# A change to a kernel

A Trainium2 kernel in raw Bass. Each change is traced through the code before it is run; then its result is given, and at the end why.

## The inputs

From the reference program:

~~~python
D_MODEL = 1024
BATCH = 1
SEQ = 512
DEPTH = 2
CHUNK = 64
N_MIXERS = 2
N_A = (DEPTH + 1) // 2
N_B = DEPTH // 2
D_RNN = D_MODEL
RG_BLOCKS = 4
RG_BW = D_RNN // RG_BLOCKS
CONV_W = 4
RG_C = 8.0
SB_HEADS = 16
SB_HEAD_DIM = D_MODEL // SB_HEADS
Q_BLOCK = 128
D_FF = int(math.ceil(8 * D_MODEL / 3 / 256) * 256)
RMS_EPS = 1e-6
DEPTH_2 = 1
GRID_W = 64
HEAD_DIM = 64
NA_HEADS = 8
NA_KH_MAX = 8
NA_KW = 16
NA_QBLK = 16
NA_BAND = 2 * NA_KW
NA_W = NA_HEADS * HEAD_DIM
GQA_HEADS = 8
GQA_KV_HEADS = 2
GQA_QBLK = 128
ROPE_THETA = 10000.0
GQA_Q_W = GQA_HEADS * HEAD_DIM
GQA_KV_W = GQA_KV_HEADS * HEAD_DIM
MEM_TOKENS = 256
MEM_HEADS = 4
MEM_HEAD_DIM = 128
MEM_W = MEM_HEADS * MEM_HEAD_DIM
N_BRANCH = 3
BRANCH_WIDTH = 512
GATE_W = N_BRANCH * D_MODEL
IN_W = 3 * NA_W + GQA_Q_W + 2 * GQA_KV_W + MEM_W + GATE_W
N_EXPERTS = 16
EC_CAPACITY_FACTOR = 2
D_FF_EXPERT = 1024
LN_EPS = 1e-5
DN_ALPHA = (2 * DEPTH_2) ** 0.25
DN_BETA = (8 * DEPTH_2) ** -0.25
NEG_INF = -1e30
def setup_inputs(seed=0):
    out = dict(first_inputs(seed))
    for name, value in second_inputs(seed + 1).items():
        if name != "x":
            out[name + "_2"] = value
    return out
def setup_inputs(seed=0):
    import zlib
    import numpy as np
    out = dict(_drawn_inputs(seed))
    spreads = {}
    factors = {'norm_mix_g': 2.92,
     'a_b_r': 8.0,
     'a_b_i': 8.0,
     'b_gate_2': 8.0,
     'na_rpb_2': 29.273,
     'gqa_q_gain_2': 8.0,
     'gqa_k_gain_2': 8.0,
     'ln2_b_2': 2.75}
    for name, (base, spread) in spreads.items():
        noise = np.random.default_rng([zlib.crc32(name.encode()), seed]).standard_normal(out[name].shape)
        drawn = base * np.exp(spread * noise) if base else spread * noise
        out[name] = __import__('jax').numpy.asarray(drawn.astype(out[name].dtype))
    for name, factor in factors.items():
        out[name] = (out[name] * factor).astype(out[name].dtype)
    return out
~~~

## The kernel

This version passes the check below. Parts that the changes do not touch are left out, as marked.

~~~python
import math
from collections import namedtuple
from contextlib import ExitStack
import numpy as np
import concourse.bass as bass
from concourse import mybir
F = mybir.dt.float32
R = mybir.dt.float32r
B16 = mybir.dt.bfloat16
ALU = mybir.AluOpType
ACT = mybir.ActivationFunctionType
AX = mybir.AxisListType
T = 512
D = 1024
DC = 8
FF = 2816
FH = 11
ALPHA = 2.0 ** 0.25
RMS_EPS = 1e-6
LN_EPS = 1e-5
NRAW = 6
NSPL = 3
AHEAD = 2
NE = 16
CAP = 64
# ... lines 26 to 32 stand in the diff
               ("lam", 8), ("bg", 24), ("qg", 1), ("kg", 1), ("l1g", 8), ("l1b", 8), ("l2g", 8),
               ("l2b", 8), ("eps", 2)):
    VEC[_n] = _at
    _at += _w
NVEC = _at
CST = {}
_at = 0
for _n, _w in (("ident", 128), ("ones", 128), ("bones", 128), ("anti", 128), ("tri", 128), ("nmask", 128),
               ("swap", 128), ("cos", 512), ("sin", 512), ("mask", 768), ("iota", 64)):
# ... lines 42 to 51 left out
    def did(self, *event):
        self.n += self.step
        self.at[event] = self.n
        return self.sem, self.step
# ... lines 56 to 60 left out
Part = namedtuple("Part", "u first tiles ends")
class Order:
    def __init__(self):
        self.steps, self.units, self.groups = [], [], {}
        self.bank, self.before = {}, {}
        self.free, self.freed = list(range(8)), {}
    def add(self, *step):
        self.steps.append(step)
    def claim(self, *key):
        b = self.free.pop(0)
        self.bank[key], self.before[key] = b, self.freed.get(b)
    def release(self, key, signal, *event):
        b = self.bank[key]
        assert b not in self.free
        self.freed[b] = (signal, event)
        self.free.append(b)
    def only(self, *which):
        self.free = list(which)
    def unit(self, name, idx, tiles):
        self.units.append((name, idx, tiles))
        return len(self.units) - 1
    def group(self, key, units, rhs, fresh=False, n=T, k0=0):
        parts = [u if isinstance(u, Part) else Part(self.unit(*u), 0, u[2], True) for u in units]
        self.groups[key] = Group(parts, sum(p.tiles for p in parts), n, rhs, fresh, k0)
        self.claim(*key)
    def tiles(self, key, k0, k1):
        g, k = self.groups[key], 0
        for p in g.units:
            a, b = max(k, k0), min(k + p.tiles, k1)
            if a < b:
                if a == k and p.first == 0:
                    self.add("split", p.u + AHEAD)
                self.add("mm", key, a, b)
            k += p.tiles
    def lin(self, key, units, rhs, fresh=False, n=T, k0=0):
        self.group(key, units, rhs, fresh, n, k0)
        self.tiles(key, 0, self.groups[key].total)
    def lin_steps(self, key, units, rhs, done, fresh=False, n=T, size=4):
        self.group(key, units, rhs, fresh, n)
        total = self.groups[key].total
        for k in range(0, total, size):
            self.tiles(key, k, min(k + size, total))
            if k + size >= total:
                done()
            yield
    def last(self, key):
        return "g", *key
def step(gen, n=1):
    for _ in range(n):
        if gen is not None:
            next(gen, None)
def finish(gen):
    for _ in gen:
# ... lines 114 to 124 stand in the diff
        o.add("split", u + AHEAD)
        for p in range(2):
            for w in range(2):
                o.claim("ri", n, p, w)
        o.add("gates", n, u)
        for p in range(2):
            for w in range(2):
                o.release(("ri", n, p, w), "gate", "ri", n, p, w)
    def scan_a(n):
        for p in range(2):
            o.lin(("gt", 2 * n + p), [("win", (2 * n + p,), 8)], "h")
            o.add("gelu_in", n, p)
            o.release(("gt", 2 * n + p), "scaled", "gt", 2 * n + p)
# ... lines 138 to 154 stand in the diff
        if n > 0:
            o.add("scan", n - 1)
# ... lines 157 to 169 stand in the diff
    o.release(("rs", n), "root", "rs", n)
def add_x(o, key, c, mul=1.0):
    o.add("add_x", key, c, mul)
    o.release(key, "xup", *key)
def ffn_order(o, layer, norm):
    for half in range(2):
        for f in range(FH):
            i = half * FH + f
            o.lin(("g", layer, i), [("wg", (layer, i), 8)], "h", fresh=i == 0)
            if i == 0:
                rest(o, norm - 1)
            o.lin(("u", layer, i), [("wu", (layer, i), 8)], "h")
            o.add("swiglu", layer, half, f)
            o.release(("g", layer, i), "scaled", "g", layer, i)
            o.release(("u", layer, i), "scaled", "u", layer, i)
# ... lines 185 to 192 left out
def sb_order(o):
    def project():
# ... lines 195 to 207 left out
        for c in range(0, DC, 2):
            def done(c=c):
                add_x(o, ("out", 1, c), c)
            work = o.lin_steps(("out", 1, c), [("wbo", (c, slice(None), slice(0, DC - 1)), DC - 1)], "o", done,
                               fresh=c == 0, size=2)
# ... lines 213 to 248 left out
        o.freed[b] = ("soft", ("t", DC - 1, b // 3))
    o.only(0, 1, 2, 3, 4, 5, 6, 7)
    for c in range(DC):
        key = ("out", 1, c)
# ... lines 253 to 262 left out
def mixer2_order(o):
# ... lines 264 to 277 left out
        o.bank[key], o.before[key] = b, obank[b]
# ... lines 279 to 284 left out
    def gate(g, d, size=4):
        def done():
            o.add("gate2", g, d)
            o.release(("gate", g, d), "scaled", "gate", g, d)
        gates.add((g, d))
        yield from o.lin_steps(("gate", g, d), [("w2", (22 + 8 * g + d,), 8)], "h", done, size=size)
# ... lines 291 to 491 left out
        o.freed[b] = obank[b]
# ... lines 493 to 507 left out
def experts_order(o, us):
# ... lines 509 to 518 left out
    def turned(tb):
# ... lines 520 to 650 left out
def program(nc, I, OUT, plan, stop=None):
    o = whole_order()
    S = {}
    with ExitStack() as ctx:
        def sb(name, shape, dt=F, cx=None):
            return (cx or ctx).enter_context(nc.sbuf_tensor(name, shape, dt))
        def signal(name, step=1):
            S[name] = Signal(ctx.enter_context(nc.semaphore("s_" + name)), plan[name] if plan is not None else None, step)
            return S[name]
        PS = ctx.enter_context(nc.psum_tensor("PS", [128, 8, 512], F))
        X = sb("X", [128, DC, T])
        V = sb("V", [128, NVEC])
# ... lines 663 to 667 left out
        SM = sb("SM", [128, 16])
        LB = sb("LB", [128, 16])
        dense = ExitStack()
        RS = sb("RS", [128, T], F, dense)
        ST = sb("ST", [128, T], F, dense)
        SQ = sb("SQ", [128, 2, T], F, dense)
        SA = sb("SA", [128, T], F, dense)
        HH = sb("HH", [128, DC, T], R, dense)
        HL = sb("HL", [128, DC, T], R, dense)
        RAW = [sb(f"RAW{i}", [128, 1024], F, dense) for i in range(NRAW)]
        WH = [sb(f"WH{i}", [128, 1024], R, dense) for i in range(NSPL)]
# ... lines 679 to 684 stand in the diff
        XC = [sb(f"XC{i}", [128, T], F, ph) for i in range(4)]
        XCH = [sb(f"XCH{i}", [128, T], R, ph) for i in range(4)]
# ... lines 687 to 692 stand in the diff
        for l in range(2):
            ph = ExitStack()
            MH[l] = sb(f"MH{l}", [128, FH, T], R, ph)
            ML[l] = sb(f"ML{l}", [128, FH, T], R, ph)
            G1[l] = sb(f"G1{l}", [128, 2, T], F, ph)
            S1[l] = sb(f"S1{l}", [128, 2, T], F, ph)
            U1[l] = sb(f"U1{l}", [128, 2, T], F, ph)
            ph.close()
        ph = ExitStack()
        OH = sb("OH", [128, DC, T], R, ph)
        OL = sb("OL", [128, DC, T], R, ph)
# ... lines 704 to 713 left out
        pa = ExitStack()
# ... lines 715 to 730 left out
        NV, BI = [None] * 2, [None] * 2
# ... lines 732 to 747 left out
        pa = ExitStack()
# ... lines 749 to 753 left out
        pa = ExitStack()
# ... lines 755 to 761 left out
        pa = ExitStack()
# ... lines 763 to 770 left out
        pa = ExitStack()
# ... lines 772 to 775 left out
        GT[1] = sb("GT1", [128, T], R, px)
        SL = early + late + once
# ... lines 778 to 780 left out
        SD = sb("SD", [128, 3, 4], F, px)
        GA = sb("GA", [128, 8], F, px)
        T8 = sb("T8", [16, 8], F, px)
        IR = sb("IR", [128, 128], R, px)
        px.close()
        d_vec, d_cst, d_out = signal("d_vec", 16), signal("d_cst", 16), signal("d_out", 16)
        d_x = [signal(f"d_x{i}", 16) for i in range(4)]
        d_raw = [signal(f"d_raw{i}", 16) for i in range(NRAW)]
        d_mem = signal("d_mem", 16)
        d_bias = [signal(f"d_bias{i}", 16) for i in range(2)]
        d_slot = [signal(f"d_slot{i}", 16) for i in range(NRING + 2)]
# ... lines 792 to 799 stand in the diff
            return V[:, VEC[n] + i:VEC[n] + i + 1]
        def cst(n, a=0, w=128):
            return C[:, CST[n] + a:CST[n] + a + w]
        ident, ones, bones, anti = cst("ident"), cst("ones"), cst("bones"), cst("anti")
        MF = AT[:, :, :].rearrange("p a (b n) -> p (a b) n", n=256)
        MMH = YP[1][:, 0, :, :].rearrange("p a (b n) -> p (a b) n", n=256)
        MML = YP[1][:, 1, :, :].rearrange("p a (b n) -> p (a b) n", n=256)
        NQ = [AT[:, 2 - 2 * i:4 - 2 * i, :] for i in range(2)]
        KG, VG = AT[:, 0, :], AT[:, 1, :]
# ... lines 809 to 811 left out
        units, nu = o.units, len(o.units)
        def rows(tb, h):
            return X[:, 4 * h:4 * h + 4, 128 * tb:128 * tb + 128]
        def bank(*key):
            return PS[:, o.bank[key], :]
# ... lines 817 to 820 left out
        def window(cb, t):
            return t.rearrange("p (r w) -> p r w", r=8)[:, :, BAND[cb]:BAND[cb] + 32]
        def heads_bank(h):
            return PS[:, 3 * h:3 * h + 3, :].rearrange("p a b -> p (a b)")
        def freed(*key):
            name, event = o.before[key]
            return S[name](*event)
        def slot(i):
            if i in (NEARLY, NEARLY + 1):
                return NRING + i - NEARLY
            return (i if i < NEARLY else i - 2) % NRING
        loads = []
        for i in range(8):
            for k in range(8):
                for e2 in range(2):
                    loads.append((I["wgu"][2 * i + e2, 128 * k:128 * k + 128, :], False))
            for k in range(4):
# ... lines 838 to 851 stand in the diff
                    e.wait_ge(*lin(*o.last(("br", 0, DC - 1))))
                elif i == 7:
                    e.wait_ge(*lo("g", DC - 1))
                elif i == NEARLY:
                    e.wait_ge(*lin("mix", 3))
                if i >= NRING + 2:
                    before = i - NRING - 2 if i < NEARLY + NRING + 2 else i - NRING
                    e.wait_ge(*ex("w", before // 2))
                dst = SL[j][:, :].rearrange("p (a n) -> p a n", a=2) if two else SL[j][:, :]
                e.dma_start(dst, src).then_inc(*d_slot[j].did(i))
            for c in range(DC):
                e.wait_ge(*(lnx("out", c) if c % 2 == 0 else ln("out", c)))
# ... lines 864 to 876 stand in the diff
                    for p in range(2):
                        e.wait_ge(*gate("ri", n, p, 1))
                        e.tensor_tensor(RI[p][:, 1, :], RI[p][:, 1, :], XC[2 * (n % 2) + p][:, :], ALU.mult).then_inc(
                            *pool.did("ix", n, p))
                elif kind == "scan":
                    n, = a
                    for p in range(2):
                        u = TA[p][:, 2, :]
                        e.wait_ge(*gate("mult", n, p))
                        e.wait_ge(*pool("ix", n, p))
                        e.tensor_tensor(u, u, RI[p][:, 1, :], ALU.mult).then_inc(*pool.did("u", n, p))
                elif kind == "m2_consts":
                    e.wait_ge(*xup("d", 1, 1, DC - 1))
                    e.dma_start(MF, I["mem"]).then_inc(*d_mem.did())
                elif kind == "na_bias":
# ... lines 892 to 898 left out
                    for p in range(2):
                        for r in range(8):
                            src = bass.AP(I["rpb"].tensor, (2 * c + p) * 465 + 31 * r, [[1, 16], [31, 8], [1, 48]])
                            dst = BI[c % 2][16 * r:16 * r + 16, p, :].rearrange("i (a w) -> i a w", a=8)
                            e.dma_start(dst, src).then_inc(*d_bias[c % 2].did(c, p, r))
                elif kind == "na_mask":
                    c, cb = a
                    f = BAND[cb] - 16 * cb + 16
                    if c:
                        e.wait_ge(*tr("nt", c - 1, cb))
                    elif cb == 1:
                        e.wait_ge(*att("go", 3, 3))
                    if cb == 0:
                        e.wait_ge(*gated("mask", 1))
# ... lines 913 to 924 left out
                elif kind == "branch" and a[0] == 1:
                    _, d = a
                    e.wait_ge(*gated("br", 1, d))
                    e.tensor_tensor(ACC[:, d, :], ACC[:, d, :], GX[:, d % 2, :], ALU.add).then_inc(*acc.did(1, d))
        def pool_norm(e, n, c):
            e.wait_ge(*sq(n, c))
            if c == 0:
                e.tensor_copy(SA[:, :], SQ[:, 0, :]).then_inc(*sa.did(n, 0))
            else:
                e.wait_ge(*sa(n, c - 1))
                e.tensor_tensor(SA[:, :], SA[:, :], SQ[:, c % 2, :], ALU.add).then_inc(*sa.did(n, c))
        def x_ready(e, n, c):
# ... lines 937 to 943 stand in the diff
            e.wait_ge(*d_raw[u % NRAW](u))
            if u >= NSPL:
                e.wait_ge(*lin("u", u - NSPL))
            e.activation(WH[u % NSPL][:, 0:n], RAW[u % NRAW][:, 0:n], ACT.Copy).then_inc(*whs.did("u", u))
        def act_softmax(e, key, P, Sc, k, scale, free):
            if free is not None:
                e.wait_ge(*free)
            e.wait_ge(*smax("m", *key))
            e.activation(P, Sc, ACT.Exp, bias=SM[:, 4 * k + 1:4 * k + 2], scale=scale,
                         accum_out=SM[:, 4 * k + 2:4 * k + 3]).then_inc(*prob.did(*key))
        def act_turn(e, key, dst, n):
            e.wait_ge(*tr(*key))
            e.activation(dst, bank(*key)[:, 0:128 * n].rearrange("p (j q) -> p j q", j=n), ACT.Copy).then_inc(
                *turn.did(*key))
        def act_program(e):
            for i in range(4):
                e.dma_start(X[:, 2 * i:2 * i + 2, :], I["x"][:, 2 * i:2 * i + 2, :]).then_inc(*d_x[i].did())
            e.dma_start(C[:, :], I["cst"]).then_inc(*d_cst.did("c"))
            e.dma_start(WRT[:, :, :], I["wrt"]).then_inc(*d_cst.did())
# ... lines 963 to 976 stand in the diff
                    n, = a
                    if n == 0:
                        e.wait_ge(*d_vec())
                    e.wait_ge(*red("rs", n))
                    e.activation(ST[:, :], bank("rs", n), ACT.Sqrt, bias=vec("eps", 0), scale=1.0 / D).then_inc(
# ... lines 982 to 999 stand in the diff
                        for w in range(2):
                            e.wait_ge(*lin("ri", n, p, w))
                            if n:
                                e.wait_ge(*pool("u", n - 1, p))
                            e.activation(RI[p][:, w, :], bank("ri", n, p, w), ACT.Sigmoid,
                                         bias=vec(("br", "bi")[w], 2 * n + p)).then_inc(*gate.did("ri", n, p, w))
                    for p in range(2):
                        c = 2 * n + p
                        if n:
                            e.wait_ge(*lo("y", c - 2))
                        else:
                            e.wait_ge(*conv("lam"))
                        e.wait_ge(*gate("ri", n, p, 0))
                        e.activation(TA[p][:, 0, :], RI[p][:, 0, :], ACT.Exp, scale=LC[:, c:c + 1]).then_inc(
                            *gate.did("a", n, p))
                        e.activation(TA[p][:, 1, :], RI[p][:, 0, :], ACT.Tanh, scale=LC[:, 8 + c:9 + c]).then_inc(
                            *gate.did("t", n, p))
                        e.wait_ge(*gate("a", n, p))
                        e.activation(TA[p][:, 2, :], TA[p][:, 0, :], ACT.Square).then_inc(*gate.did("q", n, p))
                elif kind == "decay":
                    n, = a
                    for p in range(2):
                        e.wait_ge(*conv("max", n, p))
                        e.activation(TA[p][:, 2, :], TA[p][:, 2, :], ACT.Sqrt).then_inc(*gate.did("mult", n, p))
                elif kind == "gelu":
                    n, = a
                    for p in range(2):
                        e.wait_ge(*scaled("gt", 2 * n + p))
                        e.activation(GG[p][:, :], GG[p][:, :], ACT.Gelu_apprx_tanh).then_inc(*gate.did("gelu", n, p))
                elif kind == "scan":
                    n, = a
                    for p in range(2):
                        e.wait_ge(*conv("y", n, p))
                        e.activation(YH[:, 2 * n + p, :], TA[p][:, 1, :], ACT.Copy).then_inc(*hi.did("y", 2 * n + p))
                elif kind == "swiglu":
                    l, half, f = a
                    z, i = f % 2, half * FH + f
                    e.wait_ge(*scaled("g", l, i))
                    e.activation(S1[l][:, z, :], G1[l][:, z, :], ACT.Silu).then_inc(*silu.did("f", l, i))
                    e.wait_ge(*mul("f", l, i))
                    e.activation(MH[l][:, f, :], U1[l][:, z, :], ACT.Copy).then_inc(*hi.did("m", l, half, f))
                elif kind == "scores":
                    c, _ = a
                    e.wait_ge(*att("sc", c))
                    for p in range(2):
                        e.activation(ZP[p][:, :], heads_bank(p)[:, 0:1280], ACT.Sigmoid, scale=-1.0).then_inc(*soft.did("pp", c, p))
# ... lines 1046 to 1048 left out
                        e.activation(ZP[p][:, :], ZP[p][:, :], ACT.Copy, scale=-1.0).then_inc(*soft.did("p", c, p))
                elif kind == "weigh":
                    c, p = a
                    e.wait_ge(*stick("e", c, p))
# ... lines 1053 to 1092 left out
                elif kind == "gqa_score":
# ... lines 1094 to 1096 left out
                    for y in range(2):
                        if 4 * c + u >= 2:
                            e.wait_ge(*tr("gt2", *divmod(4 * c + u - 2, 4), y))
                        e.activation(PG[2 * k + y][:, :], bank("gs", c, u, y), ACT.Exp, bias=SM[:, 8 * k + 2 + y:8 * k + 3 + y],
                                     scale=0.125, accum_out=SM[:, 8 * k + 4 + y:8 * k + 5 + y]).then_inc(
# ... lines 1102 to 1132 left out
                elif kind == "merged":
                    d, = a
                    e.wait_ge(*gated("acc", d))
                    e.activation(GH[:, d, :], ACC[:, d, :], ACT.Copy, scale=0.5).then_inc(*hi.did("g", d))
                elif kind == "stat":
                    n, tb = a
                    e.wait_ge(*ln("var", n, tb))
                    e.activation(SD[:, 0, tb:tb + 1], MV[:, tb, 1:2], ACT.Sqrt, bias=vec("eps", 1)).then_inc(
                        *lnx.did("sd", n, tb))
                elif kind == "norm":
                    n, tb = a
                    e.wait_ge(*ln("shift", n, tb))
                    e.activation(XF[:, tb, 0:512], bank(("mix", "fin")[n], tb, 0), ACT.Identity,
                                 bias=SD[:, 2, tb:tb + 1], scale=SD[:, 1, tb:tb + 1]).then_inc(*lnx.did("x", n, tb))
                    if n and tb < 3:
                        e.activation(XF[:, tb, 512:1024], bank("fin", tb, 1), ACT.Identity, bias=SD[:, 2, tb:tb + 1],
                                     scale=SD[:, 1, tb:tb + 1]).then_inc(*lnx.did("x", 1, tb, 1))
                elif kind == "x_turn":
# ... lines 1151 to 1154 left out
                    e.wait_ge(*ln("x", 0, tb))
                    if tb == 0:
                        e.wait_ge(*wlo("u", nu - 1))
                    e.activation(XH[:, tb, :], XF[:, tb, :], ACT.Copy).then_inc(*hi.did("xh", tb))
                elif kind == "affinity":
                    e.wait_ge(*route("sub"))
                    e.activation(AF[:, :], AF[:, :], ACT.Exp).then_inc(*prob.did("route"))
# ... lines 1162 to 1176 left out
                elif kind == "y_out":
                    i, n = a
                    e.wait_ge(*ex("y", i))
                    e.wait_ge(*xs("gw", i // 2))
                    if i:
                        e.wait_ge(*ex("sc", i - 1, 3, 1))
                    e.activation(YOH[:, 512 * n:512 * n + 512], bank("y", i, n), ACT.Copy, scale=GA[:, i:i + 1]).then_inc(
                        *hi.did("y2", i, n))
                elif kind == "halves":
# ... lines 1186 to 1188 left out
                    for h in range(2):
                        e.wait_ge(*xup("sc", 6, tb, h))
                        e.activation(XH[:, tb, 512 * h:512 * h + 512].rearrange("p (c t) -> p c t", c=4), rows(tb, h),
                                     ACT.Copy).then_inc(*hi.did("sum", tb, h))
                elif kind == "out" and a[0] % 2 == 0:
                    c, = a
                    e.wait_ge(*tr("ot", c))
                    e.activation(X[:, c, :], bank("ot", c), ACT.Identity, bias=vec("l2b", c), scale=vec("l2g", c)).then_inc(
                        *lnx.did("out", c))
# ... lines 1198 to 1211 stand in the diff
            e.tensor_tensor(dst, src, high.bitcast(F), ALU.subtract).then_inc(*lo.did(*event))
        def dve_scaled(e, dst, src, done, event, m=1.0, r=None):
            r = RS[:, 0:T] if r is None else r
            e.wait_ge(*lin(*done))
            if m == 1.0:
                e.tensor_tensor(dst, src, r, ALU.mult).then_inc(*scaled.did(*event))
            else:
                e.scalar_tensor_tensor(out=dst, in0=src, scalar=m, in1=r, op0=ALU.mult, op1=ALU.mult).then_inc(
                    *scaled.did(*event))
        def dve_softmax_max(e, key, Sc, k, scale):
            m, nm = SM[:, 4 * k:4 * k + 1], SM[:, 4 * k + 1:4 * k + 2]
            if Sc is not None:
                e.wait_ge(*att(*key))
                e.tensor_reduce(m, Sc, AX.X, ALU.max).then_inc(*masked.did(*key))
            e.wait_ge(*masked(*key))
            e.tensor_scalar(nm, m, -scale, None, ALU.mult).then_inc(*smax.did("m", *key))
        def dve_softmax_div(e, key, P, k):
            su, ri = SM[:, 4 * k + 2:4 * k + 3], SM[:, 4 * k + 3:4 * k + 4]
            e.wait_ge(*prob(*key))
# ... lines 1231 to 1236 stand in the diff
                    u, = a
                    if u < nu:
                        dve_split(e, u)
                elif kind == "high":
                    n, c = a
                    x_ready(e, n, c)
                    if n + c == 0:
                        e.wait_ge(*d_vec())
                    if c >= 2:
                        e.wait_ge(*lo("h", n, c - 2))
                    name, i = NORMS[n]
                    e.tensor_scalar(GX[:, c % 2, :], X[:, c, :], vec(name, i + c), None, ALU.mult).then_inc(*gx.did(n, c))
                elif kind == "low":
                    n, c = a
                    dve_low(e, HL[:, c, :], GX[:, c % 2, :], HH[:, c, :], "h", n, c)
                elif kind == "rest":
                    n, = a
                    e.wait_ge(*root("rs", n))
                    e.reciprocal(RS[:, :], ST[:, :]).then_inc(*rsv.did(n))
                    e.wait_ge(*rsv(n))
                elif kind == "conv":
                    c, = a
# ... lines 1259 to 1277 stand in the diff
                    e.wait_ge(*conv("lam", 0))
                    e.scalar_tensor_tensor(out=LC[:, 0:8], in0=LC[:, 8:16], scalar=-8.0, in1=LC[:, 0:8], op0=ALU.mult,
                                           op1=ALU.add).then_inc(*conv.did("lam", 1))
                    e.wait_ge(*conv("lam", 1))
                    e.tensor_scalar(LC[:, 8:16], LC[:, 0:8], -1.0, None, ALU.mult).then_inc(*conv.did("lam"))
                elif kind == "gelu_in":
                    n, p = a
                    dve_scaled(e, GG[p][:, :], bank("gt", 2 * n + p), o.last(("gt", 2 * n + p)), ("gt", 2 * n + p))
                elif kind == "decay":
                    n, = a
                    for p in range(2):
                        t, u = TA[p][:, 1, :], TA[p][:, 2, :]
# ... lines 1290 to 1295 stand in the diff
                    n, = a
                    for p in range(2):
                        at, t, u = TA[p][:, 0, :], TA[p][:, 1, :], TA[p][:, 2, :]
                        e.wait_ge(*pool("u", n, p))
                        e.tensor_tensor_scan(t, at, u, 0.0, ALU.mult, ALU.add).then_inc(*conv.did("h", n, p))
# ... lines 1301 to 1307 stand in the diff
                    if key == ("sc", 0, c):
                        e.wait_ge(*xs("alpha", c))
                    if m == 1.0:
                        e.tensor_tensor(X[:, c, :], X[:, c, :], bank(*key), ALU.add).then_inc(*xup.did(*key))
                    else:
                        e.scalar_tensor_tensor(out=X[:, c, :], in0=bank(*key), scalar=m, in1=X[:, c, :], op0=ALU.mult,
                                               op1=ALU.add).then_inc(*xup.did(*key))
                elif kind == "swiglu":
                    l, half, f = a
                    z, i = f % 2, half * FH + f
                    dve_scaled(e, G1[l][:, z, :], bank("g", l, i), o.last(("g", l, i)), ("g", l, i))
                    dve_scaled(e, U1[l][:, z, :], bank("u", l, i), o.last(("u", l, i)), ("u", l, i))
                    e.wait_ge(*scaled("u", l, i))
                    e.wait_ge(*silu("f", l, i))
                    e.tensor_tensor(U1[l][:, z, :], U1[l][:, z, :], S1[l][:, z, :], ALU.mult).then_inc(*mul.did("f", l, i))
                    dve_low(e, ML[l][:, f, :], U1[l][:, z, :], MH[l][:, f, :], "m", l, half, f)
                elif kind == "sb_consts":
                    e.tensor_copy(IB[:, 0:128], ident).then_inc(*stick.did("ident"))
                    e.tensor_copy(IB[:, 128:256], cst("nmask")).then_inc(*stick.did("consts"))
# ... lines 1327 to 1330 left out
                elif kind == "vn":
                    c, = a
                    e.wait_ge(*tr("vn", c))
                    e.tensor_copy(VN[c % 2][:, :], bank("vn", c)).then_inc(*turned.did("vn", c))
                elif kind == "stick":
                    c, p = a
                    e.wait_ge(*soft("p", c, p))
                    for i in range(4):
                        back = ZP[p][:, OFF[3 - i]:OFF[3 - i] + WID[3 - i]][:, ::-1]
                        e.tensor_tensor_scan(back, ones[:, 0:1].to_broadcast([128, WID[3 - i]]), back, 0.0, ALU.mult,
                                             ALU.add).then_inc(*stick.did("s", c, p, i))
                elif kind == "weigh":
                    c, p = a
                    e.wait_ge(*stick("s", c, p, 3))
# ... lines 1345 to 1349 left out
                elif kind == "m2_consts":
                    for n, (a0, w) in enumerate(((0, 512), (512, 256))):
                        e.wait_ge(*red("mask", n))
                        e.tensor_copy(cst("mask", a0, w), bank(("mask", "mask2")[n])[:, 0:w]).then_inc(
                            *gated.did("mask", n, "copy"))
                        if n == 1:
                            e.tensor_copy(LB[:, :], bank("mask2")[:, 256:272]).then_inc(*gated.did("lb"))
                            e.tensor_tensor(WRT[:, :, :], WRT[:, :, :],
                                            V[:, VEC["l1g"]:VEC["l1g"] + DC].unsqueeze(2).to_broadcast([128, DC, NE]),
                                            ALU.mult).then_inc(*scaled.did("router"))
                        gated.also("mask", n)
                    e.tensor_scalar(HB[:, :], V[:, VEC["bg"]:VEC["bg"] + 24], 0.5, None, ALU.mult).then_inc(*gated.did("hb"))
                    e.tensor_scalar(LC[:, 0:8], V[:, VEC["gfin"]:VEC["gfin"] + 8], ALPHA, None, ALU.mult).then_inc(
                        *gated.did("gfin"))
                elif kind == "final_x":
                    e.wait_ge(*gated("gfin"))
                    for c in range(DC):
                        e.wait_ge(*sq(4, c))
                        e.scalar_tensor_tensor(out=X[:, c, :], in0=X[:, c, :], scalar=LC[:, c:c + 1], in1=RS[:, :],
                                               op0=ALU.mult, op1=ALU.mult).then_inc(*xup.did("final", c))
# ... lines 1370 to 1633 left out
                elif kind == "out" and a[0] % 2:
                    c, = a
                    e.wait_ge(*tr("ot", c))
                    e.tensor_scalar(X[:, c, :], bank("ot", c), vec("l2g", c), vec("l2b", c), ALU.mult, ALU.add).then_inc(
                        *ln.did("out", c))
        def pe_tiles(e, key, k0, k1):
            g, k = o.groups[key], 0
            out = bank(*key)[:, 0:g.n]
            for u, first, nt, ends in g.units:
                wh, wl = WH[u % NSPL], WL[u % NSPL]
                for t in range(nt):
                    if k0 <= k < k1:
                        if t == 0:
                            e.wait_ge(*wlo("u", u))
# ... lines 1648 to 1654 left out
                        if t == nt - 1 and ends:
                            m.then_inc(*lin.did("u", u))
                            if k == g.total - 1:
                                lin.also("g", *key)
                        elif k == g.total - 1:
                            m.then_inc(*lin.did("g", *key))
                    k += 1
        def pe_operand(e, g, key, k):
            if g.rhs == "h":
                if g.fresh:
                    e.wait_ge(*lo("h", {"x": 0, "g": 1 + 2 * key[1], "qkv": 2, "qm": 4}[key[0]], k))
                return HH[:, k, :], HL[:, k, :]
            if g.rhs == "y":
                if g.fresh:
                    e.wait_ge(*lo("y", k))
                return YH[:, k, :], YL[:, k, :]
            if g.rhs == "o":
                if g.fresh:
                    e.wait_ge(*lo("o", k))
                return OH[:, k, :], OL[:, k, :]
            if g.rhs == "mem":
                if g.fresh:
                    e.wait_ge(*lo("mem", k))
                return MMH[:, k, :], MML[:, k, :]
            if g.rhs == "g":
                if g.fresh:
                    e.wait_ge(*lo("g", k))
                return GH[:, k, :], GL[:, k, :]
            kind, l, *half = g.rhs if len(g.rhs) > 2 else (*g.rhs, None)
            if kind == "m":
                if g.fresh:
                    e.wait_ge(*lo("m", l, half[0], k))
                return MH[l][:, k, :], ML[l][:, k, :]
            if g.fresh:
                e.wait_ge(*lo("b", 4 * l + k))
            return YP[l % 2][:, 0, k, :], YP[l % 2][:, 1, k, :]
        def pe_turn(e, key, parts):
            for j, src in enumerate(parts):
                m = e.transpose(bank(*key)[:, 128 * j:128 * j + 128], src, ident)
                if j == len(parts) - 1:
                    m.then_inc(*tr.did(*key))
        def pe_program(e):
# ... lines 1697 to 1706 stand in the diff
                    e.matmul(bank("rs", n), ones, SA[:, :], start=True, stop=True).then_inc(*red.did("rs", n))
                elif kind == "gates":
                    n, u = a
                    e.wait_ge(*wlo("u", u))
                    wh, wl = WH[u % NSPL], WL[u % NSPL]
                    for p in range(2):
                        for w in range(2):
                            out = bank("ri", n, p, w)
                            if o.before["ri", n, p, w]:
                                e.wait_ge(*freed("ri", n, p, w))
                            for k in range(2):
                                m, s = (w * 2 + p) * 2 + k, 2 * (n % 2) + k
                                if p + w == 0:
                                    e.wait_ge(*lo("xc", 2 * n + k))
                                ws = slice(128 * m, 128 * m + 128)
                                e.matmul(out, wh[:, ws], XCH[s][:, :], start=k == 0, stop=False)
                                e.matmul(out, wh[:, ws], XCL[s][:, :], start=False, stop=False)
                                i = e.matmul(out, wl[:, ws], XCH[s][:, :], start=False, stop=k == 1)
                            i.then_inc(*lin.did("ri", n, p, w))
                    lin.also("u", u)
                elif kind == "m2_consts":
                    for n, (a0, w) in enumerate(((0, 512), (512, 256))):
# ... lines 1729 to 1735 left out
                        m.then_inc(*red.did("mask", n))
                elif kind == "vn":
# ... lines 1738 to 1740 left out
                    e.wait_ge(*scaled("qkv", c, 2))
                    pe_turn(e, ("vn", c), [QK[z][:, 2, 128 * j:128 * j + 128] for j in range(4)])
                elif kind == "scores":
                    c, before = a
# ... lines 1745 to 1748 left out
                    if c == 0:
                        e.wait_ge(*stick("consts"))
                    else:
                        e.wait_ge(*soft("t", c - 1, 1))
                    e.wait_ge(*scaled("qkv", c, 1))
# ... lines 1754 to 1895 left out
                elif kind == "mix":
                    k, u, tbs = a
                    wh, wl = WH[u % NSPL], WL[u % NSPL]
# ... lines 1899 to 2080 left out
    for n, cb in enumerate((0, 1, 3)):
# ... lines 2082 to 2092 left out
def _layout(a):
    f = {k: np.asarray(v) for k, v in a.items()}
    col = lambda v: np.ascontiguousarray(v.reshape(-1, 128).T)
    vec = np.zeros((128, NVEC), np.float32)
# ... lines 2097 to 2133 left out
        "win": _tiles(f["a_w_in"][0]),
        "wri": wri,
        "wout": _tiles(f["a_w_out"][0]),
# ... lines 2137 to 2165 left out
~~~

## The check

Each version is built for the chip and then run in the instruction-level simulator with its race detector on. The run must end, and the outputs must be finite and agree with the reference within bounds. A version can fail by a data race, a semaphore race, a deadlock, NaN or inf, wrong values, a read of memory that it has not written, or a refusal by the build. The simulator fills memory that was never written with NaN and refuses most reads of bytes that still belong to an earlier tile. The race detector takes semaphore waits and drains, with what follows from them, as order. Queue order serves between TensorE's matmuls and transposes, except in the row-tile case below; on another engine it does not order a compute instruction's write after an earlier compute instruction's read, whatever the distance. It also counts as data races, when nothing orders them, two engines on one PSUM bank and 32-partition quadrant, reads included; two matmuls from different row tiles of one tiling mode into one bank and quadrant; and two Pool instructions in which different Q7 cores both read or both write the same 16 partitions, the cores being counted from each operand's start partition. A wait on an engine's compute instruction covers its earlier compute instructions. Most reads of SBUF or PSUM bytes last written under another tensor's name are refused, padding included.

## Change 1, to the kernel above

~~~diff
--- before.py
+++ after.py
@@ -26,7 +26,7 @@
 NEARLY = 10
 NRING = 15
 NGATE = 4
-NWIN = 20
+NWARM = 24
 VEC = {}
 _at = 0
 for _n, _w in (("gmix", 16), ("gffn", 16), ("gfin", 8), ("cw", 32), ("cb", 8), ("br", 8), ("bi", 8),
@@ -114,11 +114,19 @@
         pass
 def rglru_order(o):
     def conv(c):
-        o.lin(("x", c), [("win", (8 + c,), 8)], "h", fresh=c == 0)
+        key = ("x", c)
         if c == 0:
-            rest(o, 0)
+            o.claim("rs", 0)
+            o.group(key, [("win", (8,), 8)], "h", True)
+            for k in range(DC):
+                o.tiles(key, k, k + 1)
+                o.add("square_sum", k)
+            o.add("rest", 0)
+            o.release(("rs", 0), "root", "rs", 0)
+        else:
+            o.lin(key, [("win", (8 + c,), 8)], "h")
         o.add("conv", c)
-        o.release(("x", c), "scaled", "x", c)
+        o.release(key, "scaled", "x", c)
     def gates(n):
         u = len(o.units)
         o.units.append(("wri", (n,), 8))
@@ -138,17 +146,27 @@
             if p == 0:
                 o.add("decay", n)
         o.add("gelu", n)
+    def out(c, last):
+        key = ("out", 0, c, "last") if last else ("out", 0, c)
+        add_x(o, key, c)
+        if last or c > 3:
+            o.add("high", 1, c)
+            o.add("low", 1, c)
+    o.claim("warm0")
+    o.add("warm0")
+    o.release(("warm0",), "red", "warm0")
+    o.add("split", 0)
     o.add("high", 0, 0)
-    o.add("split", 0)
     for c in range(1, DC):
         o.add("high", 0, c)
         o.add("low", 0, c - 1)
         if c == 4:
             o.add("split", 1)
     o.add("low", 0, 7)
+    o.add("lam", 0)
     conv(0)
+    o.add("lam", 1)
     conv(1)
-    o.add("lam")
     for n in range(4):
         if n < 3:
             conv(2 * n + 2)
@@ -157,13 +175,20 @@
         if n < 3:
             conv(2 * n + 3)
         gates(n)
+        if n == 2:
+            o.add("conv_low", 7)
         scan_a(n)
     o.add("scan", 3)
-    for c in range(DC):
-        o.lin(("out", 0, c), [("wout", (c,), 8)], "y", fresh=c == 0)
-        add_x(o, ("out", 0, c), c)
-        o.add("high", 1, c)
-        o.add("low", 1, c)
+    for c in range(4):
+        o.lin(("out", 0, c), [("wout", (c, slice(None), slice(0, 6)), 6)], "y", fresh=c == 0)
+        out(c, False)
+    u = o.unit("wout", (slice(0, 4), slice(None), slice(6, 8)), 8)
+    for c in range(4):
+        o.lin(("out", 0, c, "last"), [Part(u, 2 * c, 2, c == 3)], "y", fresh=c == 0, k0=6)
+        out(c, True)
+    for c in range(4, DC):
+        o.lin(("out", 0, c), [("wout", (c,), 8)], "y")
+        out(c, False)
 def rest(o, n):
     o.claim("rs", n)
     o.add("rest", n)
@@ -679,6 +704,9 @@
         WL = [sb(f"WL{i}", [128, 1024], R, dense) for i in range(NSPL)]
         GX = sb("GX", [128, 2, T], F, dense)
         ph = ExitStack()
+        pa = ExitStack()
+        S0 = sb("S0", [128, DC, T], F, pa)
+        pa.close()
         YH = sb("YH", [128, DC, T], R, ph)
         YL = sb("YL", [128, DC, T], R, ph)
         XB = [sb(f"XB{i}", [128, T + 4], F, ph) for i in range(2)]
@@ -687,6 +715,10 @@
         XCL = [sb(f"XCL{i}", [128, T], R, ph) for i in range(4)]
         GG = [sb(f"GG{i}", [128, T], F, ph) for i in range(2)]
         RI = [sb(f"RI{i}", [128, 2, T], F, ph) for i in range(2)]
+        pa = ExitStack()
+        ON = sb("ON", [128, 128], F, pa)
+        WM = sb("WM", [128, T], R, pa)
+        pa.close()
         TA = [sb(f"TA{i}", [128, 3, T], F, ph) for i in range(2)]
         ph.close()
         MH, ML, G1, S1, U1 = [None] * 2, [None] * 2, [None] * 2, [None] * 2, [None] * 2
@@ -792,8 +824,8 @@
         lin, red, att, tr, ex = (signal(n) for n in ("lin", "red", "att", "tr", "ex"))
         whs, hi, sq, root, gate, soft, prob, turn, silu, yout, xnat, lnx = (signal(n) for n in (
             "whs", "hi", "sq", "root", "gate", "soft", "prob", "turn", "silu", "yout", "xnat", "lnx"))
-        whv, wlo, gx, lo, rsv, scaled, conv, xup, turned, stick, smax, masked, gated, roped, route, xs, mul, ln = (
-            signal(n) for n in ("whv", "wlo", "gx", "lo", "rsv", "scaled", "conv", "xup", "turned", "stick", "smax",
+        wlo, gx, lo, rsv, scaled, conv, xup, turned, stick, smax, masked, gated, roped, route, xs, mul, ln = (
+            signal(n) for n in ("wlo", "gx", "lo", "rsv", "scaled", "conv", "xup", "turned", "stick", "smax",
                                 "masked", "gated", "roped", "route", "xs", "mul", "ln"))
         sa, pool, acc, xnl = (signal(n) for n in ("sa", "pool", "acc", "xnl"))
         def vec(n, i=0):
@@ -838,14 +870,19 @@
                 for e2 in range(2):
                     loads.append((I["wdn"][2 * i + e2, 256 * k:256 * k + 256, :].rearrange("(a p) n -> p a n", p=128), True))
         def sp_program(e):
+            e.dma_start(V[:, :], I["vec"]).then_inc(*d_vec.did())
             for u, (name, idx, nt) in enumerate(units):
                 if u >= NRAW:
                     e.wait_ge(*wlo("u", u - NRAW))
                 src = I[name][idx]
                 if name in ("wbo", "w2o") and len(idx) == 3 and isinstance(idx[2], int):
                     src = src.rearrange("c p n -> p c n")
-                e.dma_start(RAW[u % NRAW][:, 0:nt * 128].rearrange("p (a b) -> p a b", a=nt), src).then_inc(
-                    *d_raw[u % NRAW].did(u))
+                elif name == "wout" and isinstance(idx[0], slice):
+                    src = src.rearrange("c p a n -> p c a n")
+                dst = RAW[u % NRAW][:, 0:nt * 128]
+                dst = (dst.rearrange("p (c a b) -> p c a b", c=4, a=2) if name == "wout" and isinstance(idx[0], slice)
+                       else dst.rearrange("p (a b) -> p a b", a=nt))
+                e.dma_start(dst, src).then_inc(*d_raw[u % NRAW].did(u))
             for i, (src, two) in enumerate(loads):
                 j = slot(i)
                 if i == 0:
@@ -864,13 +901,12 @@
                 e.dma_start(OUT[c], X[:, c, :]).then_inc(*d_out.did(c))
             e.wait_ge(*d_out(DC - 1))
         def pool_program(e):
-            e.dma_start(V[:, :], I["vec"]).then_inc(*d_vec.did())
+            e.memset(WM[:, :], 1.0).then_inc(*pool.did("warm"))
+            e.memset(ON[:, :], 1.0).then_inc(*pool.did("ones"))
             for i in range(2):
-                if i == 0:
-                    pool_norm(e, 0, 0)
                 e.memset(XB[i][:, 0:4], 0.0).then_inc(*pool.did("pad", i))
             for kind, *a in o.steps:
-                if kind == "high" and a != [0, 0]:
+                if kind == "high" and a[0]:
                     pool_norm(e, *a)
                 elif kind == "gates":
                     n, _ = a
@@ -937,7 +973,7 @@
             if n == 0:
                 e.wait_ge(*d_x[c // 2]())
             else:
-                e.wait_ge(*xup(*((None, ("out", 0, c), ("d", 0, 1, c), ("out", 1, c) if c % 2 else ("out", 1, c, "last"),
+                e.wait_ge(*xup(*((None, ("out", 0, c) if c > 3 else ("out", 0, c, "last"), ("d", 0, 1, c), ("out", 1, c) if c % 2 else ("out", 1, c, "last"),
                                   ("d", 1, 1, c))[n])))
         def act_split(e, u):
             n = units[u][2] * 128
@@ -963,14 +999,17 @@
             for kind, *a in o.steps:
                 if kind == "split":
                     u, = a
-                    if NWIN + AHEAD <= u < nu:
+                    if u < nu:
                         act_split(e, u)
                 elif kind == "high":
                     n, c = a
                     x_ready(e, n, c)
-                    if c >= 2:
-                        e.wait_ge(*sa(n, c - 2))
-                    e.activation(SQ[:, c % 2, :], X[:, c, :], ACT.Square).then_inc(*sq.did(n, c))
+                    if n == 0:
+                        e.activation(S0[:, c, :], X[:, c, :], ACT.Square).then_inc(*sq.did(0, c))
+                    else:
+                        if c >= 2:
+                            e.wait_ge(*sa(n, c - 2))
+                        e.activation(SQ[:, c % 2, :], X[:, c, :], ACT.Square).then_inc(*sq.did(n, c))
                     e.wait_ge(*gx(n, c))
                     e.activation(HH[:, c, :], GX[:, c % 2, :], ACT.Copy).then_inc(*hi.did("h", n, c))
                 elif kind == "rest":
@@ -982,18 +1021,25 @@
                         *root.did("rs", n))
                 elif kind == "conv":
                     c, = a
-                    n, s = c // 2, c % 4
+                    n, p, s = c // 2, c % 2, c % 4
+                    e.wait_ge(*scaled("x", c))
+                    if c >= 4:
+                        e.wait_ge(*pool("ix", c // 2 - 2, p))
+                    e.activation(XC[s][:, :], XB[p][:, 4:T + 4], ACT.Identity, bias=vec("cb", c),
+                                 scale=vec("cw", 24 + c)).then_inc(*gate.did("tap", c))
                     e.wait_ge(*conv(c))
                     if n >= 2:
                         e.wait_ge(*lin("ri", n - 2, 1, 1))
                     e.activation(XCH[s][:, :], XC[s][:, :], ACT.Copy).then_inc(*hi.did("xc", c))
-                elif kind == "lam":
+                elif kind == "lam" and a[0] == 0:
                     lam = V[:, VEC["lam"]:VEC["lam"] + 8]
+                    e.wait_ge(*d_vec())
                     e.activation(LC[:, 8:16], lam, ACT.Abs).then_inc(*gate.did("lam", 0))
                     e.wait_ge(*gate("lam", 0))
                     e.activation(LC[:, 8:16], LC[:, 8:16], ACT.Exp, scale=-1.0).then_inc(*gate.did("lam", 1))
                     e.wait_ge(*gate("lam", 1))
                     e.activation(LC[:, 8:16], LC[:, 8:16], ACT.Ln, bias=1.0).then_inc(*gate.did("lam", 2))
+                    e.activation(SM[:, 0:1], vec("eps", 0), ACT.Sqrt).then_inc(*gate.did("lam", 3))
                 elif kind == "gates":
                     n, _ = a
                     for p in range(2):
@@ -1198,14 +1244,7 @@
         def dve_split(e, u):
             n = units[u][2] * 128
             wh, wl, raw = WH[u % NSPL][:, 0:n], WL[u % NSPL][:, 0:n], RAW[u % NRAW][:, 0:n]
-            if u < NWIN + AHEAD:
-                e.wait_ge(*d_raw[u % NRAW](u))
-                if u >= NSPL:
-                    e.wait_ge(*lin("u", u - NSPL))
-                e.tensor_copy(wh, raw).then_inc(*whv.did("u", u))
-                e.wait_ge(*whv("u", u))
-            else:
-                e.wait_ge(*whs("u", u))
+            e.wait_ge(*whs("u", u))
             e.tensor_tensor(wl, raw, wh.bitcast(F), ALU.subtract).then_inc(*wlo.did("u", u))
         def dve_low(e, dst, src, high, *event):
             e.wait_ge(*hi(*event))
@@ -1231,6 +1270,8 @@
             e.reciprocal(ri, su).then_inc(*smax.did("r", *key))
             e.wait_ge(*smax("r", *key))
             e.tensor_scalar(P, P, ri, None, ALU.mult).then_inc(*smax.did("p", *key))
+        def conv_low(e, c):
+            dve_low(e, XCL[c % 4][:, :], XC[c % 4][:, :], XCH[c % 4][:, :], "xc", c)
         def dve_program(e):
             for kind, *a in o.steps:
                 if kind == "split":
@@ -1259,19 +1300,19 @@
                     p, s = c % 2, c % 4
                     if c < 2:
                         e.wait_ge(*pool("pad", p))
-                    if c >= 4:
-                        e.wait_ge(*pool("ix", c // 2 - 2, p))
                     dve_scaled(e, XB[p][:, 4:T + 4], bank("x", c), o.last(("x", c)), ("x", c))
-                    e.wait_ge(*scaled("x", c))
-                    e.tensor_scalar(XC[s][:, :], XB[p][:, 4:T + 4], vec("cw", 24 + c), vec("cb", c), ALU.mult,
-                                    ALU.add).then_inc(*conv.did(c, 3))
+                    if c:
+                        conv_low(e, c - 1)
+                    e.wait_ge(*gate("tap", c))
                     for j in (2, 1, 0):
-                        e.wait_ge(*conv(c, j + 1))
+                        if j < 2:
+                            e.wait_ge(*conv(c, j + 1))
                         e.scalar_tensor_tensor(out=XC[s][:, :], in0=XB[p][:, 1 + j:T + 1 + j], scalar=vec("cw", 8 * j + c),
                                                in1=XC[s][:, :], op0=ALU.mult, op1=ALU.add).then_inc(
                             *(conv.did(c, j) if j else conv.did(c)))
-                    dve_low(e, XCL[s][:, :], XC[s][:, :], XCH[s][:, :], "xc", c)
-                elif kind == "lam":
+                elif kind == "conv_low":
+                    conv_low(e, *a)
+                elif kind == "lam" and a[0] == 1:
                     lam = V[:, VEC["lam"]:VEC["lam"] + 8]
                     e.tensor_scalar(LC[:, 0:8], lam, 0.0, 8.0, ALU.min, ALU.mult).then_inc(*conv.did("lam", 0))
                     e.wait_ge(*gate("lam", 2))
@@ -1290,6 +1331,8 @@
                         e.wait_ge(*gate("q", n, p))
                         e.scalar_tensor_tensor(out=u, in0=u, scalar=1.0, in1=t, op0=ALU.add, op1=ALU.mult).then_inc(
                             *conv.did("u", n, p))
+                    for p in range(2):
+                        u = TA[p][:, 2, :]
                         e.wait_ge(*conv("u", n, p))
                         e.tensor_scalar(u, u, 0.0, None, ALU.max).then_inc(*conv.did("max", n, p))
                 elif kind == "scan":
@@ -1301,7 +1344,8 @@
                         e.wait_ge(*conv("h", n, p))
                         e.wait_ge(*gate("gelu", n, p))
                         e.tensor_tensor(t, t, GG[p][:, :], ALU.mult).then_inc(*conv.did("y", n, p))
-                        dve_low(e, YL[:, 2 * n + p, :], t, YH[:, 2 * n + p, :], "y", 2 * n + p)
+                    for p in range(2):
+                        dve_low(e, YL[:, 2 * n + p, :], TA[p][:, 1, :], YH[:, 2 * n + p, :], "y", 2 * n + p)
                 elif kind == "add_x":
                     key, c, m = a
                     e.wait_ge(*(ex(*key) if key[0] == "sc" else lin(*o.last(key))))
@@ -1697,10 +1741,23 @@
             for kind, *a in o.steps:
                 if kind == "mm":
                     pe_tiles(e, *a)
-                elif kind == "rest":
+                elif kind == "warm0":
+                    e.wait_ge(*pool("warm"))
+                    for i in range(NWARM):
+                        m = e.matmul(bank("warm0"), WM[:, 0:128], WM[:, :], start=True, stop=True)
+                    m.then_inc(*red.did("warm0"))
+                elif kind == "square_sum":
+                    c, = a
+                    e.wait_ge(*sq(0, c))
+                    if c == 0:
+                        e.wait_ge(*pool("ones"))
+                        if o.before["rs", 0]:
+                            e.wait_ge(*freed("rs", 0))
+                    m = e.matmul(bank("rs", 0), ON[:, :], S0[:, c, :], start=c == 0, stop=c == DC - 1)
+                    if c == DC - 1:
+                        m.then_inc(*red.did("rs", 0))
+                elif kind == "rest" and a[0]:
                     n, = a
-                    if n == 0:
-                        e.wait_ge(*d_cst())
                     if o.before["rs", n]:
                         e.wait_ge(*freed("rs", n))
                     e.wait_ge(*sa(n, 7))
~~~

### Trace

1. The hunks in order.
- Constants: `NWIN` goes, `NWARM = 24` comes.
- `rglru_order`, first part: `conv(0)` claims bank `("rs", 0)` and interleaves one tile of `("x", 0)` with `square_sum` steps. It adds `rest` 0 as a bare step.
- Second part: `warm0` claims a bank, `split` 0 moves first, and `lam` becomes 0 and 1. `conv_low` 7 is added, and the `wout` products for c<4 are split 6+2 through `Part`s of one shared unit.
- SBUF: `S0` (16 KiB) lies under `YH`; `ON` and `WM` (2.5 KiB) lie under `TA`.
- Signals: `whv` is removed.
- SP: the `V` load moves here, and a 4-D `wout` load is added.
- Pool: memsets of `WM` and `ON`; no `pool_norm` for norm 0.
- `x_ready`: norm 1 waits the `"last"` key for c<4.
- ACT: all splits, squares into `S0`, conv's first tap, lam, a Sqrt into `SM`.
- DVE: split loses its copy; `conv_low` is deferred by one conv; decay and scan loops are split in two.
- PE: `warm0` and `square_sum` are added; `rest` runs only for n>0, and its `d_cst` wait is deleted.

2. Banks. `claim("warm0")` takes bank 0 and releases it to the event `red("warm0")`, which PE increments on the 24th matmul. Then `rs 0` takes bank 1 and `x 0` bank 2, so the interleaved accumulation groups share no bank. `before["rs", 0]` is None. By the Trainium skill's PSUM page, a first matmul clears only its own bank, so `start=c == 0` in bank 1 does not disturb bank 2. Closed.

3. Does `S0` clash with `YH`? ACT writes `S0[:, c, :]`, and PE reads it after `e.wait_ge(*sq(0, c))`. `YH` is first written at `scan` 0 after `conv("y", 0, p)`. That chain runs back through `scaled("x", 0)`, `rsv(0)`, `root` and `red("rs", 0)`, the last square_sum. `ON` and `WM` die before `TA[0]` is written, because ACT's `gates` 0 follows `lin("ri", ...)`, a later PE matmul. PE waits `pool("warm")` and `pool("ones")` before reading them. Pool memsets SBUF, which is legal. Closed.

4. Splits. Unit 0 is split first and unit 1 at c==4; unit u+2 is split at the start of unit u. In `conv(0)` only the k=0 call meets `a == k`, so there is one split. In `rglru_order`, ACT's `lin("u", u - 3)` is always earlier in step order. For the shared unit U, `p.first == 0` holds at c=0 only, and `ends` at c==3 increments `lin("u", U)`. No duplicate or missing unit. `src` becomes [128, 4, 2, 128], matching `RAW` viewed as c=4, a=2, b=128: 1024 columns. Closed.

5. Conv, c=0: DVE writes `XB[0]`; ACT waits `scaled("x", 0)` and writes `XC[0]`. DVE waits `gate("tap", 0)`, then does j=2, 1, 0 with `conv(c, 2)` and `conv(c, 1)` awaited. At c=2, `XB[0]` is rewritten: is the write ordered after tap 0's read? In conv 1 DVE ran `conv_low(0)`, which waits `hi("xc", 0)`, and ACT did that after `conv(0)`. Yes. At c=4, ACT overwrites `XC[0]` after `pool("ix", 0, 0)`. That follows `gate("ri", 0, 0, 1)`, hence `lin("ri", ...)`, hence PE's `lo("xc", 0)`, which covers the DVE read. Last: `conv_low` 7 stands after gates 2 and before gates 3, which needs it. Closed.

6. Do the two additions to `X[:, c, :]` for c<4 race on DVE, where the second reads what the first wrote? DVE order is add 0, add 1, split U (placed at unit U-2, c=2), add 2, add 3, then last 0. PE's `wlo("u", U)` before the last-0 matmul covers adds 0 and 1, and DVE waits `lin` of last 0. After it, DVE's `high` 1,0 calls `x_ready`, waiting `xup("out", 0, 0, "last")`, which covers adds 2 and 3. The addition for last 2 is thus ordered. Closed by `x_ready`.

7. Lam. ACT waits `d_vec()`; DVE waits `gate("lam", 2)` before reading `LC[:, 8:16]`. `SM[:, 0:1]` is written here, long before the softmax users, and later ACT increments are awaited by DVE. The split decay loop still waits `conv("u", n, p)`, and the split scan loop keeps `hi("y", ...)`. Closed.

8. The deleted PE wait. Before, `rest` 0 had `if n == 0: e.wait_ge(*d_cst())`, ahead of the first use of `ones`, a slice of `C`. `C` is written by ACT's `e.dma_start(C[:, :], I["cst"]).then_inc(*d_cst.did("c"))`. `square_sum` uses `ON`, so norm 0 no longer needs `C`. Norm 1 does: `ffn_order` calls `rest(o, norm - 1)` and PE runs `e.matmul(bank("rs", n), ones, SA[:, :], ...)`. The waits left are `freed("rs", n)` and `sa(n, 7)`.

9. Does another chain carry the DMA's completion there? `sa(1, 7)` is Pool after `sq(1, c)` from ACT. ACT only issued the `C` load; issue is not completion, and the Trainium skill's DMA page says the ordering a kernel author has is the completion semaphore. ACT's loop begins with no `d_cst` wait, and its `split`, `high`, `rest`, `conv`, `lam`, `gates`, `decay`, `gelu` and `scan` handlers wait `d_vec`, `d_x`, `d_raw` or compute signals. The DVE handlers for the same steps, and Pool's, wait none either. SP waits `wlo`. PE's `mm`, `gates` and `square_sum` show none, apart from seven unprinted lines inside `pe_tiles`. The load of `d_cst` on the same ACT queue as `d_x` gives nothing, since the `d_x` loads are issued before it.

10. So the PE read of `ones` at `rest` 1 and the DMA write of `C` have no semaphore path in the printed lines. By time the load would have landed, so the value would likely be right, but the detector takes only waits as order for this pair. Any `d_cst("c")` wait in an unprinted later handler comes after this step.

11. Weighing. The new aliases, deferred lows and split sums all close. The unordered pair DMA write of `C` against the first matmul with `ones` stands on every schedule and is met at norm 1. The forecast is a data race.

Verdict before the run: it fails with a data race (chance of passing: 8 in 100).

### Result

The version was refused by the build.

~~~text
AssertionError: memset: ap has dtype dt.float32r, which MEMSET cannot write (the compiler back end fails NEFF generation with NCC_IXCG864, an ISA check); memset a float32 bitcast of the access pattern instead, ap.bitcast(dt.float32), which fills it with the constant's float32 bits (a float32r matmul truncates the low 12 mantissa bits of whatever the tile holds)
  line 2217, in kernel: plan = _build(_bacc.Bacc("TRN2", target_bir_lowering=False, num_devices=1), arrays, None)
  line 2212, in _build: return program(nc, aps, out, plan, stop)
  line 2111, in program: block.gpsimd(pool_program)
  line 904, in pool_program: e.memset(WM[:, :], 1.0).then_inc(*pool.did("warm"))
~~~

## Trying a fix

The message says that MEMSET cannot write `dt.float32r`. The change sets this off itself: `WM = sb("WM", [128, T], R, pa)` gives the warm-up operand the float32r type, and `e.memset(WM[:, :], 1.0)` at line 904 hands that type to Pool. The next memset writes `ON`, which is float32, and the `XB` pads are float32 too, so `WM` is the only printed case. The repair has to fill the same bytes through a float32 view. Retyping `WM` would change the warm-up matmuls, so the view is the narrower place. Steps 8 to 10 found a separate fault that the refusal hides: PE lost its `d_cst()` wait, and `rest` 1 reads `ones` from `C`. The wait belongs there, before PE's first printed use of `C`; norm 0 keeps using `ON`.

~~~diff
--- before.py
+++ after.py
@@ -902,5 +902,5 @@
             e.wait_ge(*d_out(DC - 1))
         def pool_program(e):
-            e.memset(WM[:, :], 1.0).then_inc(*pool.did("warm"))
+            e.memset(WM[:, :].bitcast(F), 1.0).then_inc(*pool.did("warm"))
             e.memset(ON[:, :], 1.0).then_inc(*pool.did("ones"))
             for i in range(2):
@@ -1759,4 +1759,6 @@
                 elif kind == "rest" and a[0]:
                     n, = a
+                    if n == 1:
+                        e.wait_ge(*d_cst())
                     if o.before["rs", n]:
                         e.wait_ge(*freed("rs", n))
~~~

The float32 view satisfies the memset rule, covers the same bytes and stores 1.0, whose low mantissa bits are zero. The `d_cst()` wait at norm 1 orders both constant loads before `ones`, and later readers follow through `red("rs", 1)`; both loads are issued before ACT's loop, so it cannot deadlock. What remains is risk in the left-out lines, such as the `Part` offsets, in the 4-D load, and in the overlays, which the build has not yet reached. A pass is the likelier outcome. Chance of passing: 82 in 100.

The patched version passed the check.

The run confirms that the float32 view ends the refusal and that the patched version passes the simulator's check; it was not run on a chip. The patch cures the fault; of the change it takes back only the removal of PE's `d_cst()` wait, and it puts the wait at norm 1, not at norm 0. The float32 view was not run without the `d_cst` hunk, so the "separate fault" that the try names, and with it the need for that hunk, is not proven. The forecast puts "the overlays" among what "the build has not yet reached", but their `sb` calls precede the failing `pool_program`.

## Why change 1 failed

The rule comes from the message: MEMSET cannot write a float32r access pattern. The assertion fires while the first instruction of `pool_program` is traced, before any order between engines is examined. Before the change, the memsets printed in that function wrote only the `XB` pads, which are float32, so the rule was never met.

The bitcast alters only how the memset sees the tile; the matmul still reads `WM` as float32r.

On a chip. The build refuses this version, so no program exists and nothing reaches a chip.

The trace in hindsight. Step 3 went wrong. It closed the memsets with "Pool memsets SBUF, which is legal", having tested memory and engine but not dtype. The declarations stand side by side in the diff: `ON` takes `F`, `WM` takes `R`. The older `e.memset(XB[i][:, 0:4], 0.0)` writes an `F` tile, so it gave no precedent for an `R` destination. The printed DVE code uses `high.bitcast(F)` when it subtracts an `R` tile, a sign that the dtype of such an operand matters.

Steps 8 to 10 followed a different suspicion, the deleted `d_cst` wait. The patched version puts that wait back at `rest` 1, but its pass does not show that the wait was needed. The refusal came first, so the forecast of a data race was never tested: not run. Step 11 could rank that race first because step 3 had already closed the memsets.

To carry over. When a change adds a `memset`, check the declared dtype of its destination as well as its memory and engine: a float32r tile needs a float32 bitcast of the access pattern.
